# A change to a kernel

A Trainium2 kernel in Tile. Each change is traced through the code before it is run; then its result is given, and at the end why.

## The inputs

From the reference program:

~~~python
D_MODEL = 1024
BATCH = 1
SEQ = 2048
DEPTH = 1
D_MIX = D_MODEL
GLA_WIDTH = D_MIX // 2
GLA_HEADS = 4
GLA_DK = GLA_WIDTH // 2 // GLA_HEADS
GLA_DV = GLA_WIDTH // GLA_HEADS
GLA_RANK = 16
GLA_TAU = 16.0
GLA_CHUNK = 64
DSA_WIDTH = D_MIX - GLA_WIDTH
DSA_HEADS = 8
DSA_DH = DSA_WIDTH // DSA_HEADS
DSA_PATTERN = ((128, 1), (512, 4), (2048, 16))
DSA_BLOCK = 128
REL_BUCKETS = 32
REL_MAX_DIST = 2048
D_FF = 4 * D_MODEL
EPS = 1e-6
NEG = -1e30
IN_SPLITS = (
    GLA_HEADS * GLA_DK,
    GLA_HEADS * GLA_DK,
    GLA_WIDTH,
    GLA_WIDTH,
    GLA_RANK,
    DSA_WIDTH,
    DSA_WIDTH,
    DSA_WIDTH,
)
D_IN = sum(IN_SPLITS)
kernel_name = "hymba_gla_dilated_swa_block"
_drawn_inputs = setup_inputs
def setup_inputs(seed: int = 0) -> dict:
    key = jax.random.key(seed)
    ks = jax.random.split(key, 16)
    f32 = jnp.float32
    nrm = lambda k, shape, scale: jax.random.normal(k, shape, f32) * scale
    return {
        "x": jax.random.normal(ks[0], (BATCH, SEQ, D_MODEL), f32),
        "attn_norm_g": 1.0 + nrm(ks[1], (DEPTH, D_MODEL), 0.02),
        "w_in": nrm(ks[2], (DEPTH, D_MODEL, D_IN), D_MODEL ** -0.5),
        "gla_gate_w2": nrm(ks[3], (DEPTH, GLA_RANK, GLA_HEADS * GLA_DK), GLA_RANK ** -0.5),
        "gla_gate_b": nrm(ks[4], (DEPTH, GLA_HEADS * GLA_DK), 0.1),
        "gla_norm_g": 1.0 + nrm(ks[5], (DEPTH, GLA_WIDTH), 0.02),
        "rel_bias": nrm(ks[6], (REL_BUCKETS, DSA_HEADS), 0.1),
        "w_out": nrm(ks[7], (DEPTH, D_MIX, D_MODEL), D_MIX ** -0.5),
        "mlp_norm_g": 1.0 + nrm(ks[8], (DEPTH, D_MODEL), 0.02),
        "w_ff1": nrm(ks[9], (DEPTH, D_MODEL, D_FF), D_MODEL ** -0.5),
        "w_ff2": nrm(ks[10], (DEPTH, D_FF, D_MODEL), D_FF ** -0.5),
        "final_norm_g": 1.0 + nrm(ks[11], (D_MODEL,), 0.02),
    }
def setup_inputs(seed=0):
    import zlib
    import numpy as np
    out = dict(_drawn_inputs(seed))
    spreads = {}
    factors = {'attn_norm_g': 2.97,
     'gla_gate_b': 3.05,
     'gla_norm_g': 6.558,
     'rel_bias': 6.869,
     'mlp_norm_g': 10.689,
     'final_norm_g': 7.989}
    for name, (base, spread) in spreads.items():
        noise = np.random.default_rng([zlib.crc32(name.encode()), seed]).standard_normal(out[name].shape)
        drawn = base * np.exp(spread * noise) if base else spread * noise
        out[name] = __import__('jax').numpy.asarray(drawn.astype(out[name].dtype))
    for name, factor in factors.items():
        out[name] = (out[name] * factor).astype(out[name].dtype)
    return out
~~~

## The kernel

This version passes the check below. Parts that the changes do not touch are left out, as marked.

~~~python
import math
from contextlib import ExitStack
import numpy as np
import concourse.bass as bass
import concourse.tile as tile
from concourse import mybir
from concourse.masks import make_identity
F32 = mybir.dt.float32
FR = mybir.dt.float32r
I32 = mybir.dt.int32
AF = mybir.ActivationFunctionType
OP = mybir.AluOpType
AX = mybir.AxisListType
S = 2048
D = 1024
# ... lines 16 to 96 left out
def emit(tc, a, stop=99):
    nc = tc.nc
    V, A, G, T, SP = nc.vector, nc.scalar, nc.gpsimd, nc.tensor, nc.sync
    es = ExitStack()
    const = es.enter_context(tc.tile_pool(name="const", bufs=1))
    up = es.enter_context(tc.tile_pool(name="up", bufs=1))
    psum = es.enter_context(tc.tile_pool(name="psum", bufs=1, space=bass.MemoryType.PSUM))
    dram = es.enter_context(tc.tile_pool(name="dram", bufs=1, space=bass.MemoryType.DRAM))
    def ps(tag):
        return psum.tile([128, 512], F32, name="ps_" + tag, tag=tag, bufs=BANKS[tag])
    def slot(name, dt=F32, n=SLOT):
        return up.tile([128, SLOT], dt, name=name, tag="u", bufs=25)[:, :n]
    def view(t, shape):
        n = int(np.prod(shape))
        names = "abcd"[:len(shape)]
        return t[:, :n].rearrange(f"p ({' '.join(names)}) -> p {' '.join(names)}", **dict(zip(names, shape)))
    def bcast_row(ap, n):
        return bass.AP(tensor=ap.tensor, offset=ap.offset, ap=[[0, 128], [1, n]])
    def mm3(out, sh, sl, mh, ml, first, last, **kw):
        T.matmul(out, sh, mh, start=first, stop=False, **kw)
        T.matmul(out, sl, mh, start=False, stop=False, **kw)
        T.matmul(out, sh, ml, start=False, stop=last, **kw)
    def token_rows(ap, c, row, width=D):
        return bass.AP(tensor=ap.tensor, offset=ap.offset + c * 128 * row,
                       ap=[[row, 16], [16 * row, 8], [1, width]])
    A.preload_act_table_set("natural_log_exp_and_others")
    ident = const.tile([128, 128], F32, name="ident")
    make_identity(nc, ident)
    perm = const.tile([128, 128], F32, name="perm")
    G.memset(perm, 0.0)
    G.affine_select(out=perm, in_=perm, compare_op=OP.not_equal, fill=1.0, base=0, pattern=[[-1, 16], [-16, 8]],
                    channel_multiplier=1)
    pair = const.tile([128, 2], F32, name="pair")
    eps, mhalf = pair[:, 0:1], pair[:, 1:2]
    V.memset(eps, EPS)
    V.memset(mhalf, -0.5)
    stats = const.tile([128, 48], F32, name="stats")
    gn = stats[:, 44:]
    stat_at = [0]
    def stat(n=1):
        if stat_at[0] + n > 44:
            stat_at[0] = 0
        s = stats[:, stat_at[0]:stat_at[0] + n]
        stat_at[0] += n
        return s
    def rstd_of(ssq, width, n=1, bias=eps):
        r = stat(n)
        A.activation(r, ssq, AF.Ln, bias=bias, scale=1.0 / width)
        A.activation(r, r, AF.Exp, scale=-0.5)
        return r
    def normed(src, dst, g):
        ss = stat()
        A.activation(dst, src, AF.Square, accum_out=ss)
        r = rstd_of(ss, D)
        V.scalar_tensor_tensor(dst, src, r, g, op0=OP.mult, op1=OP.mult)
    def split_transposed(src, dst, tags="cd"):
        for q in range(2):
            pv = view(ps(tags[q]), (4, 128))
            for k in range(4):
                T.transpose(pv[:, k, :], src[:, (4 * q + k) * 128:(4 * q + k + 1) * 128], ident)
            oh, ol = dst(q)
            A.activation(oh, pv, AF.Copy)
            V.tensor_tensor(ol, pv, oh.bitcast(F32), op=OP.subtract)
    def T_slots(name, n):
        return [[[view(slot(f"{name}{b}{q}{i}", FR), (4, 512)) for i in range(2)] for q in range(2)] for b in range(n)]
    def T_of(m, t):
        return lambda q: [m[t // 4][q][i][:, :, t % 4 * 128:t % 4 * 128 + 128] for i in range(2)]
    def T_at(m, c, b, cols=slice(0, 512)):
        return [m[b][c // 4][i][:, c % 4, cols] for i in range(2)]
    def log_sigmoid(e, p):
        A.activation(e, p, AF.Abs)
        A.activation(e, e, AF.Exp, scale=-1.0)
        A.activation(e, e, AF.Ln, bias=1.0)
        V.scalar_tensor_tensor(e, p, 0.0, e, op0=OP.min, op1=OP.subtract)
    gqD = dram.tile([2, 128, S], F32, name="gqD")
    gkD = dram.tile([2, 128, S], F32, name="gkD")
    gvD = dram.tile([S, 512], F32, name="gvD")
    srD = dram.tile([S, 512], F32, name="srD")
    glD = dram.tile([S, 256], F32, name="glD")
    qD = [dram.tile([128, 2, S], F32, name=f"qD{p}") for p in range(4)]
    kD = [dram.tile([128, 2, S], F32, name=f"kD{p}") for p in range(4)]
    vD = dram.tile([S, 512], F32, name="vD")
    vN = dram.tile([S, 512], F32, name="vN")
    boD = [[dram.tile([S, 132], F32, name=f"boD{p}_{b}") for b in range(2)] for p in range(4)]
    mixD = dram.tile([S, D], F32, name="mixD")
    hD = dram.tile([S, D], F32, name="hD")
    hTD = dram.tile([2, 7, 128, 4, 512], F32, name="hTD")
    actD = dram.tile([NPH, 128, 8, 2, 256], F32, name="actD")
    rowD = dram.tile([8, 3, 384], F32, name="rowD")
    rbD = [dram.tile([8, 128, 384], F32, name=f"rbD{d}") for d in range(3)]
    x2 = a["x"].rearrange("o s d -> (o s) d")
    misc = slot("misc", FR)
    gB = misc[:, :D].bitcast(F32)
    w2b, w2raw = misc[:, D + 512:D + 768], misc[:50, D + 768:D + 1024]
    gTs = [misc[:, D + 768 + 128 * i:D + 896 + 128 * i] for i in range(2)]
    small = const.tile([128, 96], F32, name="small")
    lows = [misc[:, 2 * D:2 * D + 50], small[:, :50].bitcast(FR)]
    GP = 1056
    xp, bp, acc = slot("xp"), slot("bp"), [slot("acc") for _ in range(3)]
    CX, c11, c12, c21, c22, last = [t[:, GP * q:GP * q + GP] for t in acc for q in range(2)]
    stg_ring = view(last, (4, 264))
    stg_at = [0]
    def stage():
        stg_at[0] = (stg_at[0] + 1) % 4
        return stg_ring[:, stg_at[0]]
    groups = [("dv", DV, 256), ("gr", GR, 264), ("dq", DQ, 128), ("dk", DK, 128), ("dq", DQ + 256, 128),
              ("dk", DK + 256, 128), ("gq", GQ, 128), ("gk", GK, 128), ("gv", GV, 256)]
    NG = len(groups)
    scales = {"dq": -0.125, "gq": 0.125}
    order, linked = (1, 2, 5, 6, 3, 7, 4), (1, 2, 6, 5, 7, 3, 4)
    chained = lambda g: groups[g % NG][2] == 128
    jobs = [(g, j) for g in range(2 * NG) for j in (linked if chained(g) else order)]
    swapped = [False, False]
    for g in range(2, 2 * NG):
        swapped.append(swapped[-1] == chained(g - 1))
    w_in = a["w_in"].rearrange("o (c p) n -> p (o c) n", p=128)
    raw_slots = [slot("wraw") for _ in range(2)]
    raws = [view(t, (2, 4, 264)) for t in raw_slots]
    combs = [slot("wcomb", FR) for _ in range(3)]
    TF = {j: [slot(f"tb{j}", FR) for _ in range(2 if j < 7 else 1)] for j in order}
    xt = slot("xt")
    TF[7].append(slot("wcomb", FR))
    TB = {j: [view(t, (4, 512)) for t in TF[j]] for j in order}
    xs = [t[:, D * q:D * q + D] for t in (xp, bp) for q in range(2)] + [c22[:, :D], last[:, :D]]
    xs += [xt[:, D * q:D * q + D] for q in range(2)]
    gD, wD = dram.tile([1, D], F32, name="gD"), dram.tile([17, 256], F32, name="wD")
    nTD = dram.tile([7, 128, 4, 512], F32, name="nTD")
    def raw_of(g, n):
        w = groups[g % NG][2]
        if w > 128:
            return raws[n][:, :, :, :w]
        return view(raw_slots[n][:, GP * (g % NG % 2):], (2, 4, 128))
    def load_w(g, n, k):
        if g < 2 * NG:
            _, c0, w = groups[g % NG]
            (SP if g < 2 or chained(g) else G).dma_start(raw_of(g, n)[:, k], w_in[:, 4 * k:4 * k + 4, c0 + n * w:c0 + n * w + w])
    def comb(at, w):
        t = view(combs[at % 3], (2, 4, max(w, 256)))
        return [t[:, q, :, :w] for q in range(2)]
    def prep(at):
        if at >= len(jobs):
            return
        g, j = jobs[at]
        kind, _, w = groups[g % NG]
        (a11, a12), (a21, a22) = [[raw_of(g, n)[:, k] for k in range(2)] for n in range(2)]
        hi, lo = comb(at, w)
        if chained(g):
            src = {1: a11, 2: a12, 6: a11, 5: a21, 7: a11, 3: a12, 4: a22}[j]
        else:
            src = {1: a11, 2: a12, 5: a21, 6: a21, 3: a12, 4: a22, 7: a21}[j]
        sc = scales.get(kind, 1.0)
        A.activation(hi, src, AF.Copy, scale=sc)
        if sc == 1.0:
            V.tensor_tensor(lo, src, hi.bitcast(F32), op=OP.subtract)
        else:
            V.scalar_tensor_tensor(lo, src, sc, hi.bitcast(F32), op0=OP.mult, op1=OP.subtract)
        if j == 2 and g:
            V.tensor_tensor(a21, a21, a22, op=OP.add)
        if chained(g):
            if j == 2:
                V.tensor_tensor(a11, a21, a11, op=OP.subtract)
                V.tensor_tensor(a12, a12, a11, op=OP.subtract)
            if j == 6:
                V.tensor_tensor(a11, a22, a11, op=OP.subtract)
        else:
            if j == 5:
                V.tensor_tensor(a21, a21, a11, op=OP.subtract)
                V.tensor_tensor(a12, a12, a21, op=OP.subtract)
            if j == 6:
                V.tensor_tensor(a21, a22, a21, op=OP.subtract)
        for n, k in FREE[g][j]:
            load_w(g + 1, n, k)
    FREE = {}
    for g in range(2 * NG):
        if not chained(g):
            FREE[g] = {5: [(0, 0)], 3: [(0, 1)], 4: [(1, 1)], 7: [(1, 0)]}
            if chained(g + 1):
                FREE[g] = {5: [(0, 0), (0, 1)], 7: [(1, 0), (1, 1)]}
        elif chained(g + 1):
            FREE[g] = {1: [(0, 0)], 2: [(0, 1)], 6: [(1, 1)], 5: [(1, 0)]}
        else:
            FREE[g] = {1: [(0, 0)], 2: [(1, 0)], 3: [(0, 1)], 4: [(1, 1)]}
        for j in order:
            FREE[g].setdefault(j, [])
    def gate(glow, t):
        gT, l = gTs[t % 2], lows[t % 2]
        hi = bass.AP(tensor=l.tensor, offset=l.offset, ap=[*l.ap[:1], [33, 2], [1, 16]])
        A.activation(hi, glow[:, None, :].to_broadcast([128, 2, 16]), AF.Copy)
        V.tensor_tensor(l[:, 17:33], glow, l[:, 0:16].bitcast(F32), op=OP.subtract)
        pt = ps("d")
        T.transpose(pt[:50, :128], l.bitcast(F32), ident)
        V.tensor_copy(gT[:50], pt[:50, :128])
        gated.append(t)
    def gate_product(t):
        gT = gTs[t % 2]
        pg = ps("d")[:, :256]
        T.matmul(pg, gT, w2b, start=True, stop=True)
        e = stage()[:, :256]
        log_sigmoid(e, pg)
        SP.dma_start(glD[t * 128:t * 128 + 128], e)
    def outputs(g):
        if g == 0:
            return c11, c12, c21, CX
        return (c11, c22, c21, c12) if swapped[g] else (c11, c12, c21, c22)
    by_rows = lambda v: v.rearrange("p (c i r) -> p c r i", c=4, i=8)
    def finish(g, n, k, i, q=None):
        kind, c0, w = groups[g % NG]
        tb = 2 * (g // NG) + k
        c = outputs(g)[2 * n + k]
        if w == 128:
            tk = slice(512 * tb, 512 * tb + 512)
            if kind in ("gq", "gk"):
                SP.dma_start((gqD if kind == "gq" else gkD)[n, :, tk], c[:, :512])
                return
            pr = (c0 - (DQ if kind == "dq" else DK)) // 128 + n
            lo, hi = c[:, :512], c[:, 512:1024].bitcast(FR)
            if q is None:
                q = lo
            elif kind == "dq":
                lo, hi = [by_rows(v) for v in (lo, hi)]
            A.activation(hi, q, AF.Copy)
            V.tensor_tensor(lo, q, hi.bitcast(F32), op=OP.subtract)
            SP.dma_start((qD if kind == "dq" else kD)[pr][:, :, tk], view(c, (2, 512)))
            return
        t = 4 * tb + i
        tk = slice(t * 128, t * 128 + 128)
        s = c[:, i * w:i * w + w]
        if kind == "gr":
            j = n * w
            m = min(w, 512 - j)
            sg = stage()[:, :m]
            log_sigmoid(sg, s[:, :m])
            A.activation(sg, sg, AF.Exp)
            V.tensor_tensor(s[:, :m], sg, s[:, :m], op=OP.mult)
            G.dma_start(srD[tk, j:j + m], s[:, :m])
            if m < w:
                gate(s[:, m:w], t)
            return
        j = n * w
        if kind == "dv":
            SP.dma_start(token_rows(vN[:, j:], t, 512, w), s)
        if i == 3:
            SP.dma_start((vD if kind == "dv" else gvD)[512 * tb:512 * tb + 512, j:j + w].rearrange("(i p) n -> p i n", i=4),
                         c[:, :4 * w].rearrange("p (i n) -> p i n", i=4))
    banks, held, behind, gated = [0], {}, [], []
    def bank():
        banks[0] += 1
        return ps("acao"[banks[0] % 4])
    first_w = [[combs[1], TF[7][1]], [combs[0], combs[2]]]
    def prep_block(n, k):
        w = view(first_w[n][k], (2, 4, 256))
        split(w[:, 0], w[:, 1], raws[n][:, k, :, :256])
    def block(n, k, t):
        i, e = t % 4, t % 2
        if k == e == 0:
            held["first", n, t] = bank()
        q = held["first", n, t - e][:, 256 * e:256 * e + 256]
        B = TB[((1, 2), (4, 3))[t // 4][k]]
        W = view(first_w[n][k], (2, 4, 256))
        tk = slice(i * 128, i * 128 + 128)
        for c in range(4):
            mm3(q, B[0][:, c, tk], B[1][:, c, tk], W[:, 0, c], W[:, 1, c], k == c == 0, k == 1 and c == 3)
    def taken(n, t):
        i = t % 4
        A.activation(outputs(0)[2 * n + t // 4][:, 256 * i:256 * i + 512], held["first", n, t], AF.Copy)
        for m in (i, i + 1):
            finish(0, n, t // 4, m)
    def product(at, i):
        g, j = jobs[at]
        kind, _, w = groups[g % NG]
        two = w == 256
        e = i % 2 if two else 0
        root = {6: 1, 7: 1, 4: 1, 3: 5}.get(j, j) if chained(g) else j
        if e == 0 and root == j:
            held[j, i] = ps({1: "a", 2: "c", 5: "oc"[g % 2]}[j]) if chained(g) else bank()
        p = held[root, i - e]
        B, W = TB[j], comb(at, w)
        n = w
        if w == 128:
            n = 512
            for c in range(4):
                mm3(p, W[0][:, c], W[1][:, c], B[0][:, c], B[1][:, c], root == j and c == 0, c == 3,
                    skip_group_check=True)
        else:
            q = p[:, e * w:e * w + w]
            tk = slice(i * 128, i * 128 + 128)
            for c in range(4):
                mm3(q, B[0][:, c, tk], B[1][:, c, tk], W[0][:, c], W[1][:, c], c == 0, c == 3)
        def rest():
            if two and e == 0:
                return
            m = n * (1 + e)
            X, c11, c12, c21, c22 = [v[:, (i - e) * n:(i - e) * n + m] for v in (CX, *outputs(g))]
            q = p[:, :m]
            if kind == "dq":
                q, ix, i11, i12, i21, i22 = [v.rearrange(f"p (c {o}) -> p c r i", c=4, i=8) for v, o in
                                             ((q, "r i"), *((v, "i r") for v in (X, c11, c12, c21, c22)))]
            else:
                ix, i11, i12, i21, i22 = X, c11, c12, c21, c22
            def done(*which, q=None):
                for t in range(i - e, i + 1):
                    for n, k in which:
                        finish(g, n, k, t, q)
            if chained(g):
                if j in (1, 6):
                    A.activation(ix, q, AF.Copy)
                elif j == 5:
                    A.activation(i22, q, AF.Copy)
                elif j == 4 and kind in ("dq", "dk"):
                    done((1, 0), q=q)
                elif j == 4:
                    A.activation(i21, q, AF.Copy)
                    done((1, 0))
                else:
                    v, y, of = {2: (i11, ix, (0, 0)), 7: (i22, i22, (1, 1)), 3: (i12, ix, (0, 1))}[j]
                    V.tensor_tensor(v, q, y, op=OP.add)
                    done(of)
            elif j == 1:
                A.activation(ix, q, AF.Copy)
            elif j == 2:
                V.tensor_tensor(i11, q, ix, op=OP.add)
                done((0, 0))
            elif j == 5:
                A.activation(i22, q, AF.Copy)
            elif j == 6:
                V.tensor_tensor(ix, q, ix, op=OP.add)
                V.tensor_tensor(c22, X, c22, op=OP.add)
            elif j == 3:
                V.tensor_tensor(i12, q, i22, op=OP.add)
                done((0, 1))
            elif j == 7:
                V.tensor_tensor(i22, q, i22, op=OP.add)
                V.tensor_tensor(i21, q, ix, op=OP.add)
                done((1, 1))
            else:
                V.tensor_tensor(i21, q, i21, op=OP.add)
                if kind == "gr":
                    behind.append((done, (1, 0)))
                else:
                    done((1, 0))
        return rest
    def bias_rows():
        rb, oh, rbo = xp[:33, :8], view(xp[:33, 8:], (3, 384)), view(bp[:8], (3, 384))
        SP.dma_start(rb[:32], a["rel_bias"])
        SP.dma_start(oh, a["c_onehot"])
        V.memset(rb[32:33], NEG)
        yield
        V.tensor_scalar(rb[:32], rb[:32], -1.0, None, op0=OP.mult)
        for d in range(3):
            p = ps("d")
            T.matmul(p[:8, :384], rb, oh[:, d], start=True, stop=True)
            V.tensor_copy(rbo[:, d], p[:8, :384])
        SP.dma_start(rowD, rbo)
        yield
    def spread_bias(d, h):
        row = rowD[h:, d]
        tc.keep_in_program_order(
            SP.dma_start(rbD[d][h:h + 2].rearrange("h p n -> p h n"),
                         bass.AP(tensor=row.tensor, offset=row.offset, ap=[[0, 128], [3 * 384, 2], [1, 384]])))
    def split(hi, lo, src):
        A.activation(hi, src, AF.Copy)
        V.tensor_tensor(lo, src, hi.bitcast(F32), op=OP.subtract)
    def x_load(t, dst):
        SP.dma_start(dst, x2[t * 128:t * 128 + 128])
    X = {}
    def x_stat(t):
        ss = stat()
        A.activation(c12[:, :D], xs[t], AF.Square, accum_out=ss)
        r, X[t] = stat(), stat()
        V.tensor_scalar(r, ss, 1.0 / D, EPS, op0=OP.mult, op1=OP.add)
        G.tensor_tensor(X[t], r, mhalf, op=OP.pow)
    def x_scale(t, cs=slice(0, D)):
        V.scalar_tensor_tensor(xs[t][:, cs], xs[t][:, cs], X[t], CX[:, cs], op0=OP.mult, op1=OP.mult)
    def transposed(xt, last=None, pin=False, by=ident):
        out = []
        for q in range(2):
            pv = view(ps("cd"[q]), (4, 128))
            for k in range(4):
                of = xt[:, (4 * q + k) * 128:(4 * q + k + 1) * 128]
                ins = T.transpose(pv[:, k, :], last if last is not None and 4 * q + k == 7 else of, by)
                if pin and q + k == 0:
                    tc.keep_in_program_order(ins)
            out.append(pv)
        return out
    def parts(j, i):
        return [v[:, :, i * 128:i * 128 + 128] for v in TB[j]]
    def kept(t, pv):
        for q in range(2):
            A.activation(view(xs[t][:, 512 * q:], (4, 128)), pv[q], AF.Copy)
    def first_half(t, pv):
        i = t % 4
        if t < 4:
            split(*parts(1, i), pv[0])
            split(*parts(2, i), pv[1])
            return
        t1, t2 = [view(xs[t][:, 512 * q:], (4, 128)) for q in range(2)]
        split(*parts(4, i), pv[0])
        split(*parts(3, i), pv[1])
        V.tensor_tensor(t1, pv[0], view(xs[i], (4, 128)), op=OP.subtract)
        V.tensor_tensor(t2, pv[1], t1, op=OP.subtract)
    def sum_parts(i):
        for q in range(2):
            split(*parts(5 + q, i), view(xs[i + 4][:, 512 * q:], (4, 128)))
    def sixth_sum(i):
        b21, t2 = [view(xs[k][:, 512:], (4, 128)) for k in (i, i + 4)]
        V.tensor_tensor(b21, b21, t2, op=OP.subtract)
    def last_sums(i):
        b11, t2 = view(xs[i], (4, 128)), view(xs[i + 4][:, 512:], (4, 128))
        V.tensor_tensor(b11, t2, b11, op=OP.subtract)
    def second_half():
        b = [view(bp[:, 512 * q:], (4, 128)) for q in range(4)]
        for i in range(4):
# ... lines 509 to 511 left out
            for k in range(2):
                xt = xp[:, D * k:D * k + D]
                ss = stat()
                tc.keep_in_program_order(A.activation(bp[:, :D], xt, AF.Square, accum_out=ss))
                r = rstd_of(ss, D)
                V.scalar_tensor_tensor(xt, xt, r, gB, op0=OP.mult, op1=OP.mult)
            yield
            for k in range(2):
                for q, pv in enumerate(transposed(xp[:, D * k:], pin=True, by=perm)):
                    A.activation(b[2 * k + q], pv, AF.Copy)
# ... lines 522 to 536 left out
    def load_head(h):
# ... lines 538 to 541 left out
        for part in range(2):
            t.append(slot(f"k{part + 1}", FR, S))
            rows = kD[pr][64 * hh:64 * hh + 64, part]
            pin(SP.dma_start(t[-1].bitcast(F32), bass.AP(tensor=rows.tensor, offset=rows.offset,
                                                         ap=[[2 * S, 64], [0, 2], [1, S]])), h)
            yield
    def reload(n):
        j, cs = order[n // 2], slice(1024 * (n % 2), 1024 * (n % 2) + 1024)
        t = (xp, bp)[n // 2 % 2][:, cs]
        SP.dma_start(t, nTD[j - 1].rearrange("p c s -> p (c s)")[:, cs])
        def rest():
            hi, lo = [v[:, cs] for v in TF[j]]
            tc.keep_in_program_order(A.activation(hi, t, AF.Copy))
            V.tensor_tensor(lo, t, hi.bitcast(F32), op=OP.subtract)
# ... lines 556 to 558 left out
    with tc.manual_schedule(engines={nc.tensor.engine, nc.vector.engine, nc.scalar.engine, nc.gpsimd.engine}):
# ... lines 560 to 573 left out
        gp = [ps("a") for _ in range(2)]
        for q in range(2):
            T.matmul(gp[q], one, g1[:, 512 * q:512 * q + 512], start=True, stop=True)
# ... lines 577 to 579 left out
        A.activation(w[:, 0], raws[0][:, 0, :, :256], AF.Copy)
        A.activation(CX[:, 512:D], gp[1], AF.Copy)
# ... lines 582 to 621 left out
            for k in range(2):
                load_w(1, n, k)
        SP.dma_start(gD[:, :D], a["attn_norm_g"])
        SP.dma_start(gn, a["gla_norm_g"].rearrange("o (c p) -> p (o c)", p=128))
        SP.dma_start(wD[:16], a["gla_gate_w2"].rearrange("o r k -> (o r) k"))
        SP.dma_start(wD[16:], a["gla_gate_b"])
        SP.dma_start(gB, bcast_row(gD, D))
        for r, n in ((0, 17), (17, 16), (33, 17)):
            SP.dma_start(w2raw[r:r + n].bitcast(F32), wD[:n])
        pv = turned(4)
        both(0, 2)
        x_scale(5)
        x_stat(6)
        first_half(4, pv)
        taken(1, 0)
        pv = turned(5)
        both(0, 3)
        x_scale(6)
        x_stat(7)
        first_half(5, pv)
        pv = turned(6)
        both(0, 4)
        x_scale(7)
        taken(0, 2)
        first_half(6, pv)
        pv = turned(7)
        sum_parts(0)
        both(0, 5)
        first_half(7, pv)
        both(0, 6)
        sum_parts(1)
        taken(0, 4)
        sum_parts(2)
        sum_parts(3)
        both(0, 7)
        for i in (2, 3, 1, 0):
            sixth_sum(i)
            last_sums(i)
        taken(0, 6)
        both(1, 4)
        prep(7)
        both(1, 5)
        for i in range(2):
            split(*parts(4, i), view(xs[i][:, 512:], (4, 128)))
            split(*parts(7, i), view(xs[i], (4, 128)))
        taken(1, 4)
        both(1, 6)
        split(*parts(4, 2), view(xs[2][:, 512:], (4, 128)))
        split(*parts(7, 2), view(xs[2], (4, 128)))
        both(1, 7)
        taken(1, 6)
        split(*parts(4, 3), view(xs[3][:, 512:], (4, 128)))
        split(*parts(7, 3), view(xs[3], (4, 128)))
        both(1, 2)
        both(1, 3)
        prep(8)
        taken(1, 2)
    for l in lows:
        A.activation(l[:, 16:50:33], pair, AF.Copy, scale=0.0, bias=1.0)
    for q in range(2):
        A.activation(w2b[:, 128 * q:128 * q + 128], ident, AF.Copy, scale=0.0)
    A.activation(w2b[:50], w2raw.bitcast(F32), AF.Copy)
    V.tensor_tensor(w2raw, w2raw.bitcast(F32), w2b[:50].bitcast(F32), op=OP.subtract)
    SP.dma_start(w2b[33:50].bitcast(F32), w2raw[33:].bitcast(F32))
    for gT in gTs:
        A.activation(gT, ident, AF.Copy, scale=0.0)
    other, back, bias = second_half(), [], bias_rows()
    for at in range(7, len(jobs)):
        g = jobs[at][0]
        prep(at + 2)
        if at in (7 * NG - 7, 7 * NG - 6):
            back.extend(reload(2 * (at - 7 * NG + 7) + k) for k in range(2))
        for i in range(4 if groups[g % NG][2] > 128 else 1):
            ready = gated[:]
            product(at, i)()
            for t in ready:
                gate_product(t)
                gated.remove(t)
        if behind and chained(g):
            f, *args = behind.pop(0)
            f(*args)
        if back and at >= 7 * NG - 5:
            back.pop(0)()
            back.pop(0)()
        if at in OTHER:
            next(other)
        if at == len(jobs) - 14:
            heads = load_head(0)
        if at in (len(jobs) - 13, len(jobs) - 10, len(jobs) - 9):
            next(heads)
        if at in (7 * NG + 3, 7 * NG + 5):
            next(bias)
        if 7 * NG + 8 <= at < 7 * NG + 44 and at % 3 == 0:
            spread_bias(2 - (at - 7 * NG - 8) // 12, (at - 7 * NG - 8) // 3 % 4 * 2)
    if stop <= 1:
        es.close()
        return
    def load_v(pr, br, later=lambda n, f, *args: f(*args)):
        vt = view(slot("v"), (NT, 130))
        G.memset(vt[:, :, 0:130:129], 1.0)
        v = vt[:, :, 1:129]
        src = vD[:, pr * 128:pr * 128 + 128]
        if br == 0:
            SP.dma_start(v, src.rearrange("(t p) n -> p t n", p=128))
        elif br == 1:
            w = src.rearrange("(b x r i) n -> b x i r n", b=4, r=4, i=8)
            for b in range(4):
                later(b, lambda b: [SP.dma_start(v[:, 4 * b + r], w[b, :, :, r]) for r in range(4)], b)
        else:
            SP.dma_start(v, vN[:, pr * 128:pr * 128 + 128].rearrange("(p r) n -> p r n", r=16))
        return vt
    nb = [None, None, None]
    def load_bias(d):
        n = 256 if d < 2 else 128
        t = slot(f"nb{d}")
        nb[d] = view(t, (8, n))
        if d == 2:
            nb.append(view(t[:, 1024:], (4, 256)))
        for h in range(8):
            base = rbD[d][h]
            dst = nb[2][:, h] if d == 2 else nb[3][:, h % 4]
            SP.dma_start(dst, bass.AP(tensor=base.tensor, offset=base.offset + 127 + (256 - n),
                                      ap=[[383, 128], [1, n]]))
            if d == 0:
                G.tensor_copy(nb[0][:, h].rearrange("p (w r i) -> p w r i", w=2, r=16),
                              dst.rearrange("p (w i r) -> p w r i", w=2, r=16))
            elif d == 1:
                G.tensor_copy(nb[1][:, h].rearrange("p (w j i) -> p w j i", w=8, j=4),
                              dst.rearrange("p (w i j) -> p w j i", w=8, j=4))
    packed = {}
    def pack_q(h, br, part):
# ... lines 753 to 761 left out
        G.tensor_copy(dst, src)
# ... lines 763 to 775 left out
    ring = {}
    def work(name):
        i = ring.get(name, 0)
        ring[name] = (i + 1) % 4
        return ring[name + "s"][:, i]
    class Unit:
# ... lines 782 to 784 left out
        def scores(self):
# ... lines 786 to 791 left out
            for at in range(0, len(self.ns), 2):
                sp = ps("c")
                rest = []
                for e, n in enumerate(self.ns[at:at + 2]):
# ... lines 796 to 798 left out
                    T.matmul(s, q, k_cols(k1, br, first, len(used)), start=True, stop=False)
                    yield
                    T.matmul(s, q, k_cols(k2, br, first, len(used)), start=False, stop=True)
# ... lines 802 to 805 left out
                for n, s, p, w, used, first in rest:
                    bias = nb[br][:, h, :] if w == 256 or br == 2 else nb[br][:, h, 128:]
                    nm = O[:, n, 130 + h % 2:131 + h % 2]
                    V.tensor_tensor_reduce(p, s, bias, scale=1.0, scalar=BIG, op0=OP.add, op1=OP.min, accum_out=nm)
                    A.activation(p, p, AF.Exp, bias=nm, scale=-1.0)
# ... lines 811 to 814 left out
        def transpose(self):
            pb = ps("d")
            for i, (src, _, _, _, _) in enumerate(self.blocks):
                T.transpose(pb[:, i * 128:i * 128 + 128], src, ident)
                if i < len(self.blocks) - 1:
                    yield
            w = 128 * len(self.blocks)
            self.pt = work("pt")
            turn[0] ^= 1
            if turn[0]:
                A.activation(self.pt[:, :w], pb[:, :w], AF.Copy)
            else:
                V.tensor_copy(self.pt[:, :w], pb[:, :w])
            yield
        def values(self):
            hh = self.b.h % 2
            cols = slice(hh * 65, hh * 65 + 65)
            for i, (_, n, blk, first, last) in enumerate(self.blocks):
                if n % 4 == 0 and first:
                    self.b.opsum = view(ps("a"), (4, 65))
                T.matmul(self.b.opsum[:, n % 4], self.pt[:, i * 128:i * 128 + 128], self.b.v[:, blk, cols],
                         start=first, stop=last)
                if n % 4 == 3 and last:
# ... lines 838 to 855 left out
    def combine(pr, t0, n, loaded, X):
        ts = slice(t0, t0 + n)
        R = [outs[pr, 0][:, ts], *[r[:, t0 % 8:t0 % 8 + n] for r in loaded]]
        at = (small if t0 < 8 else gst["small"])[:, t0 // 4 % 2 * 48 if n == 4 else 0:]
# ... lines 860 to 862 left out
        W = X if pr == 3 else G
        tc.keep_in_program_order(V.tensor_tensor(M, nm[0], nm[1], op=OP.min))
        V.tensor_tensor(M, M, nm[2], op=OP.min)
# ... lines 866 to 870 left out
        W.tensor_tensor(Z[:, 0], E[:, 0], den[0], op=OP.mult)
        for b in (1, 2):
            W.tensor_tensor(Z[:, 1], E[:, b], den[b], op=OP.mult)
# ... lines 874 to 877 left out
        for b in range(3):
            W.tensor_tensor(E[:, b], E[:, b], Z[:, 1], op=OP.mult)
        yield
        for t in range(0, n, 4):
            rs = [r[:, t:t + 4, 1:129].rearrange("p t (h e) -> p t h e", h=2) for r in R]
            for b, r in enumerate(rs):
                wb = E[:, b, t:t + 4].unsqueeze(3).to_broadcast([128, 4, 2, 64])
                X.tensor_tensor(r, r, wb, op=OP.mult)
# ... lines 886 to 901 left out
    def gla_start():
# ... lines 903 to 906 left out
        G.memset(ua[:, :1792], 0.0)
# ... lines 908 to 928 left out
    def gla_load(t):
        if t < NT:
            tk = slice(t * 128, t * 128 + 128)
            SP.dma_start(gst["g"][t % 2], glD[tk])
            SP.dma_start(gst["gq"][t % 2], gqD.rearrange("j p s -> p j s")[:, :, tk])
            SP.dma_start(gst["gk"][t % 2], gkD.rearrange("j p s -> p j s")[:, :, tk])
    def gla_load_v(t):
        if t < NT:
            tk = slice(t * 128, t * 128 + 128)
            SP.dma_start(gst["gv"][t % 2], gvD[tk])
            SP.dma_start(gst["sr"][t % 2], srD[tk])
    def gla_decay(t):
        g, ep, em = gst["g"][t % 2], gst["ep"][t % 2], gst["em"][t % 2]
        pb = view(ps("o"), (2, 256))
        for j in range(2):
            T.matmul(pb[:, j, :130], g[:, j * 128:j * 128 + 128], gst["rT"], start=True, stop=True)
        A.activation(ep, pb[:, :, :130], AF.Exp)
        A.activation(em, pb[:, :, :128], AF.Exp, scale=-1.0)
        G.tensor_tensor(em, em, gst["gk"][t % 2], op=OP.mult)
        for s in range(2):
            r = slice(64 * s, 64 * s + 64)
            G.tensor_tensor(gst["eq"][t % 2][r, :, s], ep[r, :, :128], gst["gq"][t % 2][r], op=OP.mult)
        if t:
            G.tensor_tensor(gst["w"][t % 2], gst["ep"][1 - t % 2][:, :, 129], ep[:, :, 128], op=OP.mult)
    def gla_scores(t):
        em, pa = gst["em"][t % 2], view(ps("o"), (4, 128))
        for j in range(2):
            T.matmul(pa[:, 2 * j:2 * j + 2], em[:, j], gst["eq"][t % 2][:, j], start=True, stop=True)
        V.copy_predicated(gst["AT"], gst["cm"][:, None, :].to_broadcast([128, 4, 128]), pa)
    def gla_steps():
# ... lines 959 to 962 left out
        for t in range(NT):
# ... lines 964 to 969 left out
            po = view(ps("o"), (2, 256))
            for j in range(2):
                for s in range(2):
                    h, oh = 2 * j + s, po[:, j, s * 128:s * 128 + 128]
                    T.matmul(oh, eq[:, j, s], st[:, j], start=True, stop=False)
                    T.matmul(oh, at[:, h], gv[:, h * 128:h * 128 + 128], start=False, stop=True)
            A.activation(o.rearrange("p (j s) e -> p j (s e)", s=2), po, AF.Copy)
# ... lines 977 to 979 left out
            if more:
                kn = gst["kn"]
                pk = view(ps("o"), (2, 128))
                for j in range(2):
                    T.transpose(pk[:, j], em[:, j], ident)
                A.activation(kn, pk, AF.Copy)
# ... lines 986 to 990 left out
            G.tensor_tensor(o, o, view(sr, (4, 128)), op=OP.mult)
            for h in range(4):
                A.activation(o[:, h], o[:, h], AF.Copy, scale=rr[:, h:h + 1])
            issue_later(6, token_rows(mixD, t, D, width=512), o.rearrange("p h e -> p (h e)"))
            yield
            if more:
                pi, w = view(ps("o"), (2, 256)), gst["w"][1 - t % 2]
                for j in range(2):
                    T.matmul(pi[:, j], kn[:, j], gv[:, j * 256:j * 256 + 256], start=True, stop=True)
# ... lines 1000 to 1002 left out
                for j in range(2):
                    A.activation(st[:, j], st[:, j], AF.Copy, scale=w[:, j:j + 1])
# ... lines 1005 to 1015 left out
    def load_wo(n):
        for _ in range(n):
# ... lines 1018 to 1021 left out
            if c < 4:
                for j, n in ((1, 0), (12, 1)):
                    hi, lo = block_view(j, c)
                    r = raw[:, 512 * n:512 * n + 512]
                    A.activation(hi, r, AF.Copy, scale=gn[:, c:c + 1])
                    V.scalar_tensor_tensor(lo, r, gn[:, c:c + 1], hi.bitcast(F32), op0=OP.mult, op1=OP.subtract)
# ... lines 1028 to 1031 left out
    def sum_wo(c):
# ... lines 1033 to 1036 left out
        A.activation(raw[:, :D], raw[:, :D], AF.Copy, scale=gn[:, c:c + 1])
        b11, b12, b21, b22 = [raw[:, 512 * k:512 * k + 512] for k in range(4)]
        for dst, x, y in ((b12, b12, b11), (b22, b22, b12), (b21, b21, b22), (b11, b22, b11)):
            G.tensor_tensor(dst, x, y, op=OP.subtract)
# ... lines 1041 to 1052 left out
    ring["pes"], ring["pts"] = view(slot("pe"), (4, 512)), view(slot("pt"), (4, 512))
# ... lines 1054 to 1081 left out
    def combine_at(pr, t0, n, at, steps):
        if at is not None:
            at_unit(at + AHEAD, lambda: got.update({(pr, t0 // 8): combine_load(pr, t0 // 8)}))
        def step():
            if (pr, t0) not in running:
                running[pr, t0] = combine(pr, t0, n, got[pr, t0 // 8], V if pr == 3 and t0 % 8 else G)
# ... lines 1088 to 1090 left out
    for pr in range(4):
# ... lines 1092 to 1094 left out
        for hh, br in seq:
# ... lines 1096 to 1112 left out
            elif hh:
# ... lines 1114 to 1126 left out
    for k in range(-AHEAD, NU + LAG):
# ... lines 1128 to 1145 left out
        if 0 <= k - LAG:
# ... lines 1147 to 1149 left out
            elif u.ns[-1] == HT - 1 and u.b.h % 2 and u.b.br == 1:
# ... lines 1151 to 1169 left out
    def norm_row(h, t):
        ss = stat()
        A.activation(scr, h, AF.Square, accum_out=ss)
        r = rstd_of(ss, D)
        V.scalar_tensor_tensor(h, h, r, gM, op0=OP.mult, op1=OP.mult)
        k = t % HT // 4
        for q in range(2):
            pv = view(ps("c"), (4, 128))
            for c in range(4):
                T.transpose(pv[:, c], h[:, (4 * q + c) * 128:(4 * q + c + 1) * 128], ident)
            A.activation(hb4[2 * k + q], pv, AF.Copy)
# ... lines 1181 to 1184 left out
        V.tensor_tensor(b12, b12, b11, op=OP.subtract)
        V.tensor_tensor(t2, b22, b12, op=OP.subtract)
        V.tensor_tensor(t4, b21, t2, op=OP.subtract)
        V.tensor_tensor(t3, t2, b11, op=OP.subtract)
        store_T(t, (5, b12), (6, t2), (4, t4), (7, t3))
    turns = [0]
    def token_pieces(half, first, pace):
# ... lines 1192 to 1195 left out
        def load(n):
            if n < 14:
                SP.dma_start(piece(n), hTD[half, order[n // 2] - 1][:, 2 * (n % 2):2 * (n % 2) + 2].rearrange("p c s -> p (c s)"))
        def step(at):
# ... lines 1200 to 1204 left out
            for n in parts_at.get(at, ()):
                j = order[n // 2]
# ... lines 1207 to 1213 left out
    tiles = [8 * half + i + 4 * k for half in range(2) for i in range(4) for k in range(2)]
# ... lines 1215 to 1231 left out
    def mix_block(p, e, q, tag):
        t = tiles[2 * p + e]
        pv = view(ps(tag), (4, 128))
        for k in range(4):
            of = mxs[p][:, e, (4 * q + k) * 128:(4 * q + k + 1) * 128]
            T.transpose(pv[:, k], outs[3, 0][:, t, 1:129] if t < 8 and 4 * q + k == 7 else of, ident)
# ... lines 1238 to 1240 left out
    order = (1, 2, 6, 5, 7, 3, 4)
    apart = [(g, j) for g in range(2) for j in order]
# ... lines 1243 to 1245 left out
    def load_w1(g, halves=(0, 1)):
        if g < 2 * NP:
# ... lines 1248 to 1250 left out
            for k in halves:
                G.dma_start(raw1[g % 2][:, 4 * k:4 * k + 4], w1[:, 4 * k:4 * k + 4, g0:g0 + 256])
# ... lines 1253 to 1272 left out
    def bank():
        tags.append(tags.pop(0))
        return ps(tags[-1])
# ... lines 1276 to 1293 left out
    def product1(at):
# ... lines 1295 to 1320 left out
        if j in (1, 6, 5):
            A.activation(c22 if j == 5 else X, p, AF.Copy)
        elif j == 2:
# ... lines 1324 to 1326 left out
        elif j == 7:
# ... lines 1328 to 1330 left out
        elif j == 3:
# ... lines 1332 to 1345 left out
    order = (1, 2, 6, 5, 7, 3, 4)
    combs0, raw0, held0 = [], [], {}
    def raw_block(p, e, q):
        if p < 8:
            if not raw0:
                raw0.append(view(slot("ar"), (4, 4, 128)))
            A.activation(raw0[0][:, 2 * e + q], mix_block(p, e, q, "c"), AF.Copy)
    def prep0(g):
# ... lines 1354 to 1359 left out
        j, c = order[g % 7], combs0[g % 6]
# ... lines 1361 to 1377 left out
    def product0(g):
        p, j = g // 7, order[g % 7]
        if j in (1, 2, 5):
            held0[j] = ps({1: "a", 2: "o", 5: "d"}[j])
# ... lines 1382 to 1387 left out
        V.tensor_tensor(x, b, x, op=OP.add)
# ... lines 1389 to 1397 left out
    for at in range(4):
# ... lines 1399 to 1403 left out
        if at in (0, 2):
# ... lines 1405 to 1416 left out
        b = [ps("ad"[e]), ps("ad"[e])]
# ... lines 1418 to 1454 left out
    def load_a(n, by=SP):
# ... lines 1456 to 1460 left out
    def prep_a(n):
# ... lines 1462 to 1468 left out
        else:
            A.activation(c[:, 0], r, AF.Copy, scale=-1.0)
            V.scalar_tensor_tensor(c[:, 1], r, -1.0, c[:, 0].bitcast(F32), op0=OP.mult, op1=OP.subtract)
# ... lines 1472 to 1493 left out
    def update_b(n, engines=None):
# ... lines 1495 to 1501 left out
        for e, (op, r) in enumerate(sums):
            (engines or ((G,), (V, V))[len(sums) - 1])[e].tensor_tensor(v, v, r, op=OP.add if op == "+" else OP.subtract)
# ... lines 1504 to 1510 left out
    def output(C, row, i, last=False):
        scr = fin["scr"][:, 512 * (i % 2):512 * (i % 2) + 512]
        ss, part = stat(2), stat()
        for n in range(2):
            A.activation(scr, C[n], AF.Square, accum_out=ss[:, n:n + 1])
            if n == 0:
                if last:
                    G.tensor_tensor(C[0], C[0], fin["g"][:, :512], op=OP.mult)
                A.activation(part, ss[:, 0:1], AF.Copy, bias=EPS, scale=1.0 / D)
        r = rstd_of(ss[:, 1:2], D, bias=part)
        V.scalar_tensor_tensor(C[1], C[1], r, fin["g"][:, 512:], op0=OP.mult, op1=OP.mult)
        if last:
            A.activation(C[0], C[0], AF.Copy, scale=r)
        else:
            V.scalar_tensor_tensor(C[0], C[0], r, fin["g"][:, :512], op0=OP.mult, op1=OP.mult)
        SP.dma_start(out2[row:row + 128, 512:], C[1])
        (A if last else SP).dma_start(out2[row:row + 128, :512], C[0])
# ... lines 1528 to 1536 left out
    def begin(ph):
# ... lines 1538 to 1541 left out
        for (k, m), n in RESIDUAL.items():
            if n == ph:
                for h in range(2):
                    G.dma_start(acc2[k, m][:, 2 * h:2 * h + 2],
                                h6[k // 2, k % 2, :, h, :, 512 * m:512 * m + 512], accum_op=OP.add)
    def taken(ph, i, p):
        for op, k, m in PRODUCTS[ph][3]:
            if began[k, m] == ph:
                if i == 0:
                    acc2[k, m] = view(slot("sum"), (4, 512))
                A.activation(acc2[k, m][:, i], p, AF.Copy, scale=1.0 if op == "+" else -1.0)
# ... lines 1553 to 1560 left out
    def mm2(p, n, c, i, first):
        l, r = comb_a[n % 3], comb_b[n % 3]
        tk = slice(i * 128, i * 128 + 128)
        mm3(p, l[:, 0, c, tk], l[:, 1, c, tk], r[:, 0, c], r[:, 1, c], first and n % 4 == 0 and c == 0,
            n % 4 == 3 and c == 1, skip_group_check=True)
    for at in range(len(jobs1)):
# ... lines 1567 to 1569 left out
        if at in (1, 2, 4):
# ... lines 1571 to 1588 left out
    for ph, (_, chained, _, _) in enumerate(PRODUCTS):
        if not chained:
            held2[ph % 2] = [ps(t) for t in ("acdc", "adco")[ph % 2]]
# ... lines 1592 to 1639 left out
def build(nc, inputs, stop=99):
# ... lines 1641 to 1644 left out
    for name, v in arrays.items():
        aps[name] = nc.dram_tensor(name, v.shape, mybir.dt.from_np(v.dtype), kind="ExternalInput").ap()
    aps["out"] = nc.dram_tensor("out", (1, S, D), F32, kind="ExternalOutput").ap()
# ... lines 1648 to 1657 left out
~~~

## The check

Each version is built for the chip and then run in the instruction-level simulator with its race detector on. The run must end, and the outputs must be finite and agree with the reference within bounds. A version can fail by a data race, a semaphore race, a deadlock, NaN or inf, wrong values, a read of memory that it has not written, or a refusal by the build. The simulator fills memory that was never written with NaN and refuses most reads of bytes that still belong to an earlier tile. Tile gives a tile its slot at its first write; tiles of one tag take their slots in the order in which the code first writes them, while other ready work may be reordered; a deadlock over slots is found when the kernel is built. The race detector takes semaphore waits and drains, with what follows from them, as order. Queue order serves between TensorE's matmuls and transposes, except in the row-tile case below; on another engine it does not order a compute instruction's write after an earlier compute instruction's read, whatever the distance. It also counts as data races, when nothing orders them, two engines on one PSUM bank and 32-partition quadrant, reads included; two matmuls from different row tiles of one tiling mode into one bank and quadrant; and two Pool instructions in which different Q7 cores both read or both write the same 16 partitions, the cores being counted from each operand's start partition. A wait on an engine's compute instruction covers its earlier compute instructions. Most reads of SBUF or PSUM bytes last written under another tensor's name are refused, padding included.

## Change 1, to the kernel above

~~~diff
--- before.py
+++ after.py
@@ -188,17 +188,16 @@
     misc = slot("misc", FR)
     gB = misc[:, :D].bitcast(F32)
     w2b, w2raw = misc[:, D + 512:D + 768], misc[:50, D + 768:D + 1024]
-    gTs = [misc[:, D + 768 + 128 * i:D + 896 + 128 * i] for i in range(2)]
+    gT = misc[:, D + 768:D + 1024]
     small = const.tile([128, 96], F32, name="small")
     lows = [misc[:, 2 * D:2 * D + 50], small[:, :50].bitcast(FR)]
     GP = 1056
     xp, bp, acc = slot("xp"), slot("bp"), [slot("acc") for _ in range(3)]
     CX, c11, c12, c21, c22, last = [t[:, GP * q:GP * q + GP] for t in acc for q in range(2)]
-    stg_ring = view(last, (4, 264))
     stg_at = [0]
     def stage():
-        stg_at[0] = (stg_at[0] + 1) % 4
-        return stg_ring[:, stg_at[0]]
+        stg_at[0] = (stg_at[0] + 1) % 5
+        return ring[stg_at[0]]
     groups = [("dv", DV, 256), ("gr", GR, 264), ("dq", DQ, 128), ("dk", DK, 128), ("dq", DQ + 256, 128),
               ("dk", DK + 256, 128), ("gq", GQ, 128), ("gk", GK, 128), ("gv", GV, 256)]
     NG = len(groups)
@@ -215,6 +214,8 @@
     combs = [slot("wcomb", FR) for _ in range(3)]
     TF = {j: [slot(f"tb{j}", FR) for _ in range(2 if j < 7 else 1)] for j in order}
     xt = slot("xt")
+    glog = xt[:, :512]
+    ring = [view(v, (2, 264)) for v in (last[:, :528], last[:, 528:], xt[:, 512:1040], xt[:, 1040:1568], xt[:, 1568:2096])]
     TF[7].append(slot("wcomb", FR))
     TB = {j: [view(t, (4, 512)) for t in TF[j]] for j in order}
     xs = [t[:, D * q:D * q + D] for t in (xp, bp) for q in range(2)] + [c22[:, :D], last[:, :D]]
@@ -279,21 +280,21 @@
         for j in order:
             FREE[g].setdefault(j, [])
     def gate(glow, t):
-        gT, l = gTs[t % 2], lows[t % 2]
-        hi = bass.AP(tensor=l.tensor, offset=l.offset, ap=[*l.ap[:1], [33, 2], [1, 16]])
-        A.activation(hi, glow[:, None, :].to_broadcast([128, 2, 16]), AF.Copy)
-        V.tensor_tensor(l[:, 17:33], glow, l[:, 0:16].bitcast(F32), op=OP.subtract)
         pt = ps("d")
-        T.transpose(pt[:50, :128], l.bitcast(F32), ident)
-        V.tensor_copy(gT[:50], pt[:50, :128])
+        for e in range(2):
+            l = lows[e]
+            hi = bass.AP(tensor=l.tensor, offset=l.offset, ap=[*l.ap[:1], [33, 2], [1, 16]])
+            A.activation(hi, glow[:, e, None, :].to_broadcast([128, 2, 16]), AF.Copy)
+            V.tensor_tensor(l[:, 17:33], glow[:, e], l[:, 0:16].bitcast(F32), op=OP.subtract)
+            T.transpose(pt[:50, 128 * e:128 * e + 128], l.bitcast(F32), ident)
+        V.tensor_copy(gT[:50], pt[:50, :256])
         gated.append(t)
     def gate_product(t):
-        gT = gTs[t % 2]
-        pg = ps("d")[:, :256]
-        T.matmul(pg, gT, w2b, start=True, stop=True)
-        e = stage()[:, :256]
-        log_sigmoid(e, pg)
-        SP.dma_start(glD[t * 128:t * 128 + 128], e)
+        pg = ps("d")
+        for e in range(2):
+            T.matmul(pg[:, 256 * e:256 * e + 256], gT[:, 128 * e:128 * e + 128], w2b, start=True, stop=True)
+        log_sigmoid(glog, pg)
+        SP.dma_start(glD[t * 128:t * 128 + 256].rearrange("(e p) n -> p e n", p=128), view(glog, (2, 256)))
     def outputs(g):
         if g == 0:
             return c11, c12, c21, CX
@@ -324,13 +325,14 @@
         if kind == "gr":
             j = n * w
             m = min(w, 512 - j)
-            sg = stage()[:, :m]
-            log_sigmoid(sg, s[:, :m])
+            s = view(c[:, i * w:i * w + 2 * w], (2, w))
+            x, sg = s[:, :, :m], stage()[:, :, :m]
+            log_sigmoid(sg, x)
             A.activation(sg, sg, AF.Exp)
-            V.tensor_tensor(s[:, :m], sg, s[:, :m], op=OP.mult)
-            G.dma_start(srD[tk, j:j + m], s[:, :m])
+            V.tensor_tensor(x, sg, x, op=OP.mult)
+            G.dma_start(srD[t * 128:t * 128 + 256, j:j + m].rearrange("(e p) n -> p e n", p=128), x)
             if m < w:
-                gate(s[:, m:w], t)
+                gate(s[:, :, m:w], t)
             return
         j = n * w
         if kind == "dv":
@@ -394,7 +396,7 @@
             else:
                 ix, i11, i12, i21, i22 = X, c11, c12, c21, c22
             def done(*which, q=None):
-                for t in range(i - e, i + 1):
+                for t in range(i - i % 2, i, 2) if kind == "gr" else range(i - e, i + 1):
                     for n, k in which:
                         finish(g, n, k, t, q)
             if chained(g):
@@ -430,9 +432,9 @@
                 done((1, 1))
             else:
                 V.tensor_tensor(i21, q, i21, op=OP.add)
-                if kind == "gr":
+                if kind == "gr" and i % 2:
                     behind.append((done, (1, 0)))
-                else:
+                elif kind != "gr":
                     done((1, 0))
         return rest
     def bias_rows():
@@ -683,8 +685,8 @@
     A.activation(w2b[:50], w2raw.bitcast(F32), AF.Copy)
     V.tensor_tensor(w2raw, w2raw.bitcast(F32), w2b[:50].bitcast(F32), op=OP.subtract)
     SP.dma_start(w2b[33:50].bitcast(F32), w2raw[33:].bitcast(F32))
-    for gT in gTs:
-        A.activation(gT, ident, AF.Copy, scale=0.0)
+    for q in range(2):
+        A.activation(gT[:, 128 * q:128 * q + 128], ident, AF.Copy, scale=0.0)
     other, back, bias = second_half(), [], bias_rows()
     for at in range(7, len(jobs)):
         g = jobs[at][0]
~~~

### Trace

1. The hunks, in order.
 - `gTs` (two 128-column pieces of `misc`) becomes one `gT`, columns 1792 to 2047.
 - `stage()` cycles over five pieces instead of four of `last`.
 - New `glog = xt[:, :512]`, and a `ring` of two 528-wide pieces of `last` and three of `xt`.
 - `gate` and `gate_product` handle two token tiles at once: bank `d`, both `lows`, DRAM `glD`.
 - `finish` for `gr` takes two tiles of `c`, with DRAM `srD`.
 - `done` and the `behind` append run on pairs for `gr`.
 - The zeroing of `gT` runs over its two halves.
 - No pool size changes: `up` keeps tag `u` with `bufs=25`.

2. The pair loop. For `gr`, `w` is 264, so `two` is False and `e` is 0. `range(i - i % 2, i, 2)` gives nothing for i=0, [0] for i=1, nothing for i=2 and [2] for i=3. Each pair is finished once, after both of its tiles have been summed by the preceding V instructions. For i=3, t=2: `c[:, 528:1056]`, exactly up to GP=1056. No overrun.

3. `gr` shapes. For n=0, m=min(264, 512)=264. For n=1, j=264 and m=248, so the gate columns are 248 to 263, 16 wide. `stage()[:, :, :m]` is (2, m), matching `x`. The DRAM side `srD[...256 rows, j:j+m]` viewed `p e n` is (128, 2, m). `view(v, (2, 264))` needs 528 columns: `last[:, :528]`, `last[:, 528:]` (1056−528=528) and `xt` 512–1040, 1040–1568, 1568–2096 all supply that. Tile `acc` holds 2·1056=2112 columns and `xt` comes from the same `slot`, so 2096 is inside. Closed.

4. `ring` is later rebound by `ring = {}` in the same function. Does `stage` see the wrong one? `stage` looks up `ring` when called, and its only use is `finish` for `gr`, called from the projection loop or from `behind`. The second `gr` group is g=NG+1=10, and its deferred calls are popped in the chained jobs that follow, before `ring = {}`. Closed.

5. The single `gT`. `behind` gets two entries per `gr` group (i=1 and i=3). One is popped at the end of a chained job, running `gate`, which writes `gT` and appends t. In the next `at`, `ready = gated[:]` holds it, `product` runs, then `gate_product(t)` reads `gT`; only after that is the next entry popped. So each `gT` that a `behind` entry writes is consumed before the next `gate` writes it, and Tile orders the accesses. `c21` is also used sooner than in the old four-entry version. In bank `d`, two 128-column transposes fill 256 columns and two 256-column products fill 512, one 2 KiB bank. Each product is a single start-and-stop matmul, and the two column ranges are disjoint. The PSUM page says a `first_mm` clears bits, not data, over its bank; as nothing accumulates afterwards, the first half stays.

6. Initial bytes of `gT`. The halves are zeroed by A from `ident`, then rows 0–49 are written by the V copy, so rows 50–127 are 0. `w2b` rows 50–127 are 0 likewise. `w2raw` shares the columns 1792–2047 for 50 rows, as the old `gTs` did, and its last read precedes the zeroing in program order within the same tile. Closed.

7. Lifetime of `xt`. Previously `xt` was accessed only through `xs[6]` and `xs[7]`; the functions `transposed` and `second_half` have local names `xt` of their own. Its last printed accesses were `sum_parts(2)`, `sum_parts(3)`, `sixth_sum(i)` and `last_sums(i)`, reading `xs[i + 4]` for i=2, 3. Now `xt` is also written by `stage()` in g=1 and g=10 and by `log_sigmoid(glog, pg)`. Does anything else need that slot in between?

8. Count of tag `u` tiles made before the loop:
 - `misc`: 1
 - `xp`, `bp`: 3
 - three `acc`: 6
 - two `wraw`: 8
 - three `combs`: 11
 - `TF` 1 to 6, two each: 23
 - `TF[7][0]`: 24
 - `xt`: 25
 - `TF[7].append(slot("wcomb", FR))`: 26

 Twenty-six tiles stand against `bufs=25`. The passing version therefore needs one tile to die before another is first written.

9. Which tile is written last? `TF[7][1]` is early: `first_w = [[combs[1], TF[7][1]], ...]` makes it a weight operand of the first group, read by `block(0, 1, t)`. `combs[0]` and `combs[2]` serve the other `first_w` entries. `TF[1]` and `TF[2]` are written by `first_half` for t<4, `TF[3]` and `TF[4]` for t≥4, `TF[5]` and `TF[6]` by `sum_parts`. `xp`, `bp` and the third `acc` hold `xs`; the other `acc` tiles hold `CX`, `c12` and the outputs of `taken`; `raws` are loaded and `misc` gets `gB`. `TF[7][0]` is first written in printed code by `split(*parts(7, i), view(xs[i], (4, 128)))`, after `both(1, 5)`. That follows all the old `xt` reads. So in the passing version `TF[7][0]` takes the slot that `xt` frees.

10. Could another of the 25 be free at that point? `misc` still carries `w2b` and `gT`; `xp` and `bp` serve `second_half`, `bias_rows` and `reload`; all `acc` tiles take outputs in every later group; `raws` are filled by `load_w` for g up to 17; `combs` are used by every `prep`; `TF[j]` operands are read by every `product` and rewritten by `reload`. None has had its last access. With the new uses, neither has `xt`: its next write is by `stage()` in the g=1 `gr` group and its last in g=10 or just after.

11. Does the wait resolve? The first write of `TF[7][0]` waits for a release of one `u` slot. A release depends on all accessors of the tile. For `xt` these include `gr` in g=10; for every other tile, later jobs too. Those jobs follow job `(0, 7)`, (`order` puts 7 in each unchained group), whose products read `TB[7]`, hence `TF[7][0]`, and A's stream holds the `split` in front of the later `gr` activations. The cycle is `TF[7][0]` write → slot release → `xt` accessors → products and A instructions after that write. Lines 560 to 573 and 582 to 621 are left out, but additional accesses there could not shorten the lifetimes of tiles used later.

12. Remaining places. `glog` is one buffer, reused after its DMA under Tile's tracking; the `glD` write viewed `p e n` matches the (128, 2, 256) source, rows t·128 to t·128+255. The operands of `log_sigmoid` for the gate are one SBUF and one PSUM tensor, which the PSUM page permits for VectorE (at most one input from PSUM). Nothing found.

13. Weighing. Shapes, pair indices and `gT` reuse close. The reuse of `xt` keeps a 26th tile alive against 25 slots, and the cycle holds on every schedule, before any data is computed. The forecast is a slot deadlock found when the kernel is built.

Verdict before the run: it deadlocks (chance of passing: 4 in 100).

### Result

The version deadlocked.

~~~text
DeadlockException: Deadlock detected!
Tile tb7_134 (needed by I-684, InstActivation from kernel.py::459) is waiting for a slot of tag 'u' of pool 'up' (bufs=25); all of that tag's slots are held by acc_116, acc_117, acc_118, bp_115, misc_112, tb1_124, tb1_125, tb2_126, tb2_127, tb3_132, tb3_133, tb4_135, tb4_136, tb5_128, tb5_129, tb6_130, tb6_131, wcomb_121, wcomb_122, wcomb_123, wcomb_138, wraw_119, wraw_120, xp_114, xt_137.
Tile ps_a_840 (needed by I-841, InstMatmult from kernel.py::116) is waiting for a slot of tag 'a' of pool 'psum' (bufs=2); all of that tag's slots are held by ps_a_631, ps_a_754.
Tile ps_o_854 (needed by I-855, InstMatmult from kernel.py::116) is waiting for a slot of tag 'o' of pool 'psum' (bufs=1); all of that tag's slots are held by ps_o_693.
If the tiles on a line above must be live at the same time, raise bufs= for their tag or give some of them another tag.
  line 1657, in kernel: arrays = build(nc, inputs)
  line 1650, in build: with tile.TileContext(nc, schedule_with_timeline_sim=True) as tc:
~~~

## Trying a fix

Steps 7 to 11 found this: `tb7_134` waits for a `u` slot while `xt_137` is among the 25 holders, kept live by `glog` and three `ring` pieces. Both must leave `xt`; `misc` and `last` live through the `gr` groups anyway.

~~~diff
--- before.py
+++ after.py
@@ -197,5 +197,5 @@
     stg_at = [0]
     def stage():
-        stg_at[0] = (stg_at[0] + 1) % 5
+        stg_at[0] = (stg_at[0] + 1) % 2
         return ring[stg_at[0]]
     groups = [("dv", DV, 256), ("gr", GR, 264), ("dq", DQ, 128), ("dk", DK, 128), ("dq", DQ + 256, 128),
@@ -215,6 +215,6 @@
     TF = {j: [slot(f"tb{j}", FR) for _ in range(2 if j < 7 else 1)] for j in order}
     xt = slot("xt")
-    glog = xt[:, :512]
-    ring = [view(v, (2, 264)) for v in (last[:, :528], last[:, 528:], xt[:, 512:1040], xt[:, 1040:1568], xt[:, 1568:2096])]
+    glog = misc[:, D:D + 512].bitcast(F32)
+    ring = [view(v, (2, 264)) for v in (last[:, :528], last[:, 528:])]
     TF[7].append(slot("wcomb", FR))
     TB = {j: [view(t, (4, 512)) for t in TF[j]] for j in order}
~~~

`xt` is again accessed only through `xs`, so its slot can pass to `tb7_134`. `glog` takes columns 1024 to 1535 of `misc`, between `gB` and `w2b`, and two pieces of 528 fill the 1056 columns of `last`; Tile orders their reuse. The risk is a left-out line that keeps data in those columns of `misc`, or a fault in the paired code that the deadlock hid. The printed lines show neither. Chance of passing: 85 in 100.

The patched version was refused by the build.

~~~text
DOES NOT COMPILE: [INTERNAL_ERROR] [NCC_INLA001] Unhandled exception with message: === BIR verification failed ===
Reason: Instruction output is consumed by FP32r matmult I-1247 but is not rounded to FP32r
Instruction: I-1249
Opcode: Activation
Instruction Source: (Activation: I-1249)Source Kernel "kernel:"File "kernel.py",line 167
Output index: 0
Argument AP:
Access Pattern: [[2112,128],[1,512]]
Offset: 1024
Memory Location: {misc_112}@SB<0,94176>(128x8448)#Internal DebugInfo: <misc_112||[128, 2112]>
[cut]
~~~

### A second try, on top of the first

The first try cured the slot deadlock: the build now goes on to BIR verification, and no deadlock is reported. Its patch chose a wrong home for `glog`. The cut message names Activation I-1249, which writes 512 columns at offset 1024 of `misc_112`: that is `log_sigmoid(glog, pg)` writing plain `F32`. Matmul I-1247 consumes FP32r from that tile; its printed FP32r operands there, `gT` and `w2b`, start at columns 1792 and 1536. Columns 1024 to 1535 overlap neither, so the verifier likely judges the whole tile. Writing `glog` as `FR` would round the gate logarithms. A repair has to supply `F32` space in a tile that feeds no FP32r matmul. `last` qualifies: the passing version staged these values there, and a `ring` piece of (2, 264) holds (2, 256).

~~~diff
--- before.py
+++ after.py
@@ -215,5 +215,4 @@
     TF = {j: [slot(f"tb{j}", FR) for _ in range(2 if j < 7 else 1)] for j in order}
     xt = slot("xt")
-    glog = misc[:, D:D + 512].bitcast(F32)
     ring = [view(v, (2, 264)) for v in (last[:, :528], last[:, 528:])]
     TF[7].append(slot("wcomb", FR))
@@ -294,6 +293,7 @@
         for e in range(2):
             T.matmul(pg[:, 256 * e:256 * e + 256], gT[:, 128 * e:128 * e + 128], w2b, start=True, stop=True)
-        log_sigmoid(glog, pg)
-        SP.dma_start(glD[t * 128:t * 128 + 256].rearrange("(e p) n -> p e n", p=128), view(glog, (2, 256)))
+        gl = stage()[:, :, :256]
+        log_sigmoid(gl, view(pg, (2, 256)))
+        SP.dma_start(glD[t * 128:t * 128 + 256].rearrange("(e p) n -> p e n", p=128), gl)
     def outputs(g):
         if g == 0:
~~~

No plain `F32` compute write is left in `misc` from the change, and `xt` keeps its short life. The views agree: (128, 2, 256) on the SBUF, PSUM and DRAM sides, with the two products in separate halves of the bank. The two pieces are reused in program order under Tile's waits. What remains is a fault in the paired code that neither earlier run reached, since the simulator has not yet run; the printed lines show none. Chance of passing: 88 in 100.

The patched version passed the check.

The run confirms that the patched version builds and gives right outputs in the simulator; it was not run on a chip. The patch cures the fault: `xt` ends early and the pairing stays. It gives up the change's own `glog` buffer and three of five stage pieces, so gate and `gr` pairs share two. That the verifier judges whole tiles is a reading no run tested alone, and "feeds no FP32r matmul" rests partly on left-out lines.

## Why change 1 failed

Deciding rule for the deadlock: a release depends on all accessors of the tile (Tile's rule; the message shows the slot still held). Before the change, the printed accesses of `xt`, as `xs[6]` and `xs[7]`, ended before the split that first writes `TF[7][0]`.

The second fault was the first try's own. Its rule comes from the build's message: an output consumed by an FP32r matmul has to be rounded to FP32r. In the passing version the printed compute writes into `misc` go through `FR` views, and the gate logarithms were staged in `last`.

On a chip. The build stops while the instructions are being ordered, so no program exists and nothing reaches a chip.

The trace in hindsight. Step 11 decided it, resting on the count of 26 in step 8 and the write order in step 9.

Step 11 is false in one place: "Those jobs follow job `(0, 7)`", "whose products read `TB[7]`". The job loop starts at index 7, which is group 1, and group 0 is computed by `block`, which reads only `TB` 1 to 4; the first product that reads `TB[7]` is that of job `(1, 7)`. The `gr` jobs of g=10 follow that one, so the cycle stands.

Step 11 noted left-out lines; the message settles that doubt by listing all 25 holders. The patched version passes with the pair loop and the single `gT` kept, so what steps 2 to 5 found sound in them held in the simulator. The pieces of `xt` that step 3 measured are gone from that version, and no run tested them.

To carry over. When a change puts new work into a tile whose earlier uses had ended, count the tiles of its tag against `bufs` and check whether a later first write relied on that tile's release. When moving compute writes of plain `F32` to another tile, check also whether an FP32r matmul reads that tile: the build here refused such a write although the printed FP32r operands lie in other columns.
